# A change to a kernel

A Trainium2 kernel in raw Bass. Each change is traced through the code before it is run; then its result is given, and at the end why.

## The inputs

From the reference program:

~~~python
D_MODEL = 2048
BATCH = 1
SEQ = 256
DEPTH = 1
N_MIXERS = 3
GRID_W = 64
BRANCH_W = D_MODEL
NORM_EPS = 1e-6
POOL_WINDOWS = (2, 4, 8, 16)
N_POOL_GROUPS = 4
POOL_GROUP_DIM = BRANCH_W // N_POOL_GROUPS
GLA_HEADS = 4
GLA_KEY_W = D_MODEL // 2
GLA_VAL_W = BRANCH_W
GLA_DK = GLA_KEY_W // GLA_HEADS
GLA_DV = GLA_VAL_W // GLA_HEADS
GLA_LOWRANK = 16
GLA_TAU = 16.0
GLA_CHUNK = 64
ATTN_HEAD_DIM = 128
ATTN_HEADS = BRANCH_W // ATTN_HEAD_DIM
ATTN_KV_HEADS = 4
ATTN_GROUP = ATTN_HEADS // ATTN_KV_HEADS
ATTN_Q_W = ATTN_HEADS * ATTN_HEAD_DIM
ATTN_KV_W = ATTN_KV_HEADS * ATTN_HEAD_DIM
ATTN_BLOCK = 128
ROPE_AXIS_DIM = ATTN_HEAD_DIM // 2
ROPE_THETA = 10000.0
DEPTH_2 = 2
CHUNK = 64
N_MIXERS_2 = 2
EPS = 1e-6
A_HEADS = 16
A_HEAD_DIM = 128
A_INNER = A_HEADS * A_HEAD_DIM
CONV_K = 4
B_HEADS = 16
B_HEAD_DIM = 128
B_INNER = B_HEADS * B_HEAD_DIM
LEFT_CHUNKS = 8
BAND = (LEFT_CHUNKS + 1) * CHUNK
REL_CLIP = 256
_drawn_inputs = setup_inputs
def setup_inputs(seed=0):
    out = dict(first_inputs(seed))
    for name, value in second_inputs(seed + 1).items():
        if name != "x":
            out[name + "_2"] = value
    return out
def setup_inputs(seed=0):
    import zlib
    import numpy as np
    out = dict(_drawn_inputs(seed))
    spreads = {}
    factors = {'b_mod': 3.402,
     'norm_w_2': 3.201,
     'a_out_norm_w_2': 5.351,
     'b_q_norm_w_2': 8.0,
     'b_k_norm_w_2': 8.0}
    for name, (base, spread) in spreads.items():
        noise = np.random.default_rng([zlib.crc32(name.encode()), seed]).standard_normal(out[name].shape)
        drawn = base * np.exp(spread * noise) if base else spread * noise
        out[name] = __import__('jax').numpy.asarray(drawn.astype(out[name].dtype))
    for name, factor in factors.items():
        out[name] = (out[name] * factor).astype(out[name].dtype)
    return out
~~~

## The kernel

This version passes the check below. Parts that the changes do not touch are left out, as marked.

~~~python
from contextlib import ExitStack
import numpy as np
import concourse.bass as bass
from concourse import mybir
F32 = mybir.dt.float32
F32R = mybir.dt.float32r
ACT = mybir.ActivationFunctionType
ALU = mybir.AluOpType
P = 128
D = 2048
T = 256
KT = D // P
GC = 512
GM = GC // P
SLAB_K = 2
SLABS = KT // SLAB_K
RAW_SLOTS = 4
HL_SLOTS = 8
AHEAD = 15
EPS = 1e-6
HEADS = 16
CHUNK = 64
BATCH = 4
WINDOWS = (2, 4, 8, 16)
PAD = 8
REL = 2 * T + 1
MASKED = -3e38
MOD_SLOTS = 4
U_SLOTS = 8
REACH = T // 2 + PAD
PAIRS = BATCH * (T + P)
GATES = 2 * KT
G_GRP, G_WOUT, G_A, G_AOUT, G_B, G_BOUT, G_END = 0, 4, 8, 24, 28, 44, 48
GRP_SLABS = GM // SLAB_K
HALF_SLABS = SLABS // 2
N_GRP = 4 * SLABS
N_GATE = 14
U_PIECES = 2 * KT
N_WOUT = N_GRP + 4 * GRP_SLABS
N_SLABS = N_WOUT + (G_END - G_WOUT) * SLABS
SLAB_J = 4
HALF = GC // 2
PLAIN = (0, 1, 2, 3, 4, 5, 6, 7)
SPLIT = (0, 1, 2, 4, 5, 6, 3, 7)
U_GRP = 0
U_WOUT = U_GRP + 4
U_A = U_WOUT + 2 * (G_A - G_WOUT)
U_AOUT = U_A + 2 * (G_AOUT - G_A)
U_B = U_AOUT + 2 * (G_B - G_AOUT)
U_BOUT = U_B + 7 * 4
O_H = KT
O_Z = O_H + 4
O_A = O_Z + KT
O_AO = O_A + 4
O_B = O_AO + KT
T_A = O_Z
T_B = T_A + 4
V_BMOD, V_PSC, V_FG, V_NW0, V_NW1, V_CONV = 0, 48, 64, 80, 96, 112
V_ONW, V_QNW, V_KNW, V_ALOG, V_DTB, V_END = 304, 305, 306, 307, 323, 339
C_ID, C_GT, C_ONE, C_UP, C_BD, C_M1, C_M2, C_END = 0, 128, 256, 384, 640, 768, 896, 1024
class Num:
    def __init__(self, c, var=None, mul=0):
        self.c, self.var, self.mul = c, var, mul
    def __add__(self, k):
        return Num(self.c + k, self.var, self.mul)
    def times(self, k):
        return Num(self.c * k, self.var, self.mul * k)
    @property
    def v(self):
        return self.c if self.var is None or self.mul == 0 else self.var * self.mul + self.c
class Own:
    def __init__(self, main):
        self.main, self.count, self.steps, self.loop_of = main, {}, [], None
    def also(self, sem):
        self.count[sem.name] = self.count.get(sem.name, Num(0)) + 1
        return sem
    def up(self, sem):
        self.also(sem)
        self.steps.append((sem, self.count[sem.name]))
        return sem
    def last(self, k=1):
        sem, n = self.steps[-k]
        return sem, n.v
    def reset(self):
        self.steps = [(self.main, self.count[self.main.name])]
    def enter(self, i, per):
        for s, k in per.items():
            self.count[s.name] = Num(self.count.get(s.name, Num(0)).c, i, k)
        self.loop_of = (dict(self.count), per)
        self.reset()
    def leave(self, times):
        was, per = self.loop_of
        rose = {n: self.count[n].c - was.get(n, Num(0)).c for n in self.count}
        told = {s.name: k for s, k in per.items()}
        assert {n: k for n, k in rose.items() if k} == told, (rose, told)
        for n in self.count:
            self.count[n] = Num(was[n].c + was[n].mul * times)
        self.reset()
def unit_of(g):
    if g < G_WOUT:
        return U_GRP + g
    if g < G_B:
        return U_WOUT + 2 * (g - G_WOUT)
    if g >= G_BOUT:
        return U_BOUT + 2 * (g - G_BOUT)
    i, k = divmod(g - G_B, 4)
    return U_B + 7 * i + (0, 2, 4, 5)[k]
def low_of(g, h):
    if g < G_AOUT:
        return 2 * (g - G_A) + h + 1
    i, k = divmod(g - G_B, 4)
    return 2 * (G_AOUT - G_A) + 6 * i + (0, 2, None, 4)[k] + h + 1
def first_half(g):
    return slab_of(Num(g)).c + (7 if g in (G_WOUT, G_A, G_AOUT, G_B, G_BOUT) else 4)
def slab_of(g):
    return g.times(SLABS) + (N_WOUT - G_WOUT * SLABS)
def scale_at(kt):
    return kt if kt < 5 else kt + 4 + (kt > 6)
def shift_at(kt):
    return 5 + kt if kt < 4 else 11 if kt == 4 else 16 + kt
GATE_SLOT = [k % 4 for k in range(28)] + [4, 5, 2, 3]
MOD_SLOT = [i % 4 for i in range(26)] + [4 + i % 2 for i in range(6)]
def gate_behind(n):
    if N_GATE <= n < N_GATE + 27:
        nine, k = divmod(n - N_GATE, 9)
        return 2 + 8 * nine + k if k < 8 else None
    return {9: 0, 11: 1, 47: 26, 48: 27, 49: 28, 50: 29, 52: 30, 53: 31}.get(n)
def mod_use(i):
    return MOD_SLOT[:i].count(MOD_SLOT[i])
def mod_before(i):
    return max(k for k in range(i) if MOD_SLOT[k] == MOD_SLOT[i])
def program(nc, weights, mod_w, x_t, c_d, vecs_d, consts_d, window_d, w_ab_d, bias_d, out_d):
    ctx = ExitStack()
    with ctx:
        top = [nc.sbuf_base + (-nc.sbuf_base) % 64]
        def at(name, shape, dtype, offset=None):
            size = int(np.prod(shape[1:])) * 4
            if offset is None:
                offset = top[0]
                top[0] += size + (-size) % 32
            return nc.alloc_sbuf_tensor_at(name, shape, dtype, offset=offset)
        def sem(name):
            return ctx.enter_context(nc.semaphore(name))
# ... lines 144 to 218 left out
        acc = ctx.enter_context(nc.psum_tensor("acc", [P, 2, 4 * T], F32))
        misc = ctx.enter_context(nc.psum_tensor("misc", [P, 2048], F32))
# ... lines 221 to 224 left out
        def tiles(t, n=4, w=T):
            return t[:, 0:n * w].rearrange("p (k t) -> p k t", k=n)
        def products_of(u):
            by = acc[:, u % 2].rearrange("p (m s t) -> p m s t", m=2, s=2)
            return by[:, :, 0], by[:, :, 1]
        def half_of(t, h):
            return t[:, 2 * T * h:2 * T * (h + 1)].rearrange("p (k t) -> p k t", k=2)
        def half_to(g, h):
            c = g - G_A
            if g >= G_B:
                return half_of((t0, k_s, None, t1)[(g - G_B) % 4], h)
            if c < 8:
                return half_of(t4, h)
            return vo[:, 4 * (c - 8) + 2 * h:4 * (c - 8) + 2 * h + 2] if c < 12 else half_of(gate_z[c - 12], h)
        l_d = [nc.dram_tensor(f"l{k}_d", (P, HEADS * w), F32).ap() for k, w in ((0, T), (1, P))]
        a_d = [nc.dram_tensor(f"a{k}_d", (P, HEADS * w), F32).ap() for k, w in ((0, T), (1, P))]
        bias_x = nc.dram_tensor("bias_x", (P, HEADS * T), F32).ap()
        x_d = nc.dram_tensor("x_d", (P, KT, T), F32).ap()
# ... lines 243 to 257 left out
        s_u = [sem(f"s_u{i}") for i in range(U_SLOTS)]
        s_u_used = [sem("s_u_used0"), sem("s_u_used1")]
        s_hu = sem("s_hu")
        s_u_sum = sem("s_u_sum")
# ... lines 262 to 273 left out
        s_stat = sem("s_stat")
        s_root = sem("s_root")
        s_var2 = sem("s_var2")
        s_x1 = sem("s_x1")
# ... lines 278 to 345 left out
        def _(sp):
            sp.dma_start(c_all[:], c_d.to_broadcast([P, D])).then_inc(s_c, 16)
            sp.dma_start(vecs[:], vecs_d).then_inc(s_vec, 16)
            def mod_block(i):
                if 4 <= i < 26 or i >= 28:
                    sp.wait_ge(s_mod_used, mod_before(i) + 1)
                elif i >= 26:
                    sp.wait_ge(s_pool, 2 if i == 26 else 4)
                slot = MOD_SLOT[i]
                to = mod_ring[:, slot] if slot < MOD_SLOTS else mod_late[:, slot - MOD_SLOTS]
                sp.dma_start(to, mod_w[i]).then_inc(s_mod[slot], 16)
            def u_piece(kt, half):
                slot = 2 * (kt % 4) + half
                if kt >= 4:
                    sp.wait_ge(s_u_used[half], kt - 3)
                row = (2 * kt + half) * P
                sp.dma_start(u_ring[:, slot], weights[row:row + P, :]).then_inc(s_u[slot], 16)
            def land(q, slot):
                sp.dma_start(raw[:, slot], weights[bass.ds((q + U_PIECES).times(P).v, P), :]
                             ).then_inc(s_raw[slot], 16)
            def piece(q):
                if q >= RAW_SLOTS:
                    sp.wait_ge(s_lo, q - RAW_SLOTS + 1)
                land(Num(q), q % RAW_SLOTS)
# ... lines 370 to 396 left out
            def slabs_between(a, b):
                with sp.Fori(a // 4, b // 4) as i:
                    for k in range(4):
                        sp.wait_ge(s_lo, Num(k - 3, i, 4).v)
                        land(Num(k, i, 4), k)
# ... lines 402 to 415 left out
            def x_again(j):
                pool.dma_start(xres[:, 4 * j:4 * j + 4], x_t[:, 4 * j:4 * j + 4]).then_inc(s_x_again[j], 16)
# ... lines 418 to 424 left out
                elif slot in GATE_SLOT[:k]:
                    pool.wait_ge(s_gate, max(m for m in range(k) if GATE_SLOT[m] == slot) + 1)
                else:
                    pool.wait_ge(s_pool, 4)
                row = (U_PIECES + N_SLABS + k) * P
                pool.dma_start(gate_tiles[slot], weights[row:row + P, :]).then_inc(s_gate_in[slot], 16)
                if k == 29:
                    for j in (0, 1):
                        pool.wait_ge(s_gate, 25 + j)
                        x_again(j)
            for j in (2, 3):
                pool.wait_ge(s_gate, 29 + j)
                x_again(j)
            pool.wait_ge(s_opnd, O_Z)
            pool.dma_start(ab_raw[:], w_ab_d.rearrange("p k c -> p (k c)")).then_inc(s_ab, 16)
            up = consts[:, C_UP:C_UP + T]
            up_tile = up[:, 0:P].unsqueeze(1).to_broadcast([P, BATCH, P])
            pool.wait_ge(s_ab_dve, 6)
            def decay_rows(i):
                for h in range(BATCH):
                    for b, w, at_ in ((0, T, h * T), (1, P, BATCH * T + h * P)):
                        col = b * HEADS + BATCH * i + h
                        pool.tensor_scalar(gu_t[:, at_:at_ + w], up[:, 0:w], decay[:, col:col + 1], None, ALU.mult
                                           ).then_inc(s_gu, 1)
            decay_rows(0)
            pool.wait_ge(s_opnd, O_A)
            pool.wait_ge(s_sq, 4 + 20)
            pool.dma_start(x_d, xres[:]).then_inc(s_xd, 16)
            for i in range(4):
                if i:
                    for k in range(2):
                        pool.wait_ge(s_ld[k], 16 * i)
                        pool.wait_ge(s_ad[k], 16 * i)
                pool.wait_ge(s_e, i + 1)
                for view in (dec_t[:, 0:BATCH * T].rearrange("p (h t) -> p h t", h=BATCH)[:, :, 0:P],
                             dec_t[:, BATCH * T:PAIRS].rearrange("p (h t) -> p h t", h=BATCH)):
                    pool.tensor_tensor(view, view, up_tile, ALU.mult).then_inc(s_em, 1)
                if i < 3:
                    pool.wait_ge(s_dm, i + 1)
                    decay_rows(i + 1)
                for tile, done, dst, sems in ((l_t, s_l, l_d, s_ld), (a_t, s_a, a_d, s_ad)):
                    pool.wait_ge(done, i + 1)
                    pool.dma_start(dst[0][:, BATCH * T * i:BATCH * T * (i + 1)], tile[:, 0:BATCH * T]
                                   ).then_inc(sems[0], 16)
                    pool.dma_start(dst[1][:, BATCH * P * i:BATCH * P * (i + 1)], tile[:, BATCH * T:PAIRS]
                                   ).then_inc(sems[1], 16)
            for k in range(2):
                pool.wait_ge(s_ld[k], 64)
            for k in range(2):
                pool.wait_ge(s_ad[k], 64)
            pool.wait_ge(s_xd, 16)
            block_mask = consts[:, C_BD:C_BD + P].rearrange("p (b t) -> p b t", b=4)
            def dense(out, compact, j):
                o = out[:, 0:8 * P].rearrange("p (n b t) -> p n b t", n=8, b=4)
                c = compact[:, 8 * j:8 * j + 8].unsqueeze(2).to_broadcast([P, 8, 4, 32])
                pool.tensor_tensor(o, c, block_mask.unsqueeze(1).to_broadcast([P, 8, 4, 32]), ALU.mult
                                   ).then_inc(s_dense, 1)
            def off_diagonal(col):
                mask = consts[:, col:col + P].unsqueeze(1).to_broadcast([P, BATCH, P])
                for half in range(2):
                    src = (l_x[:, 0:BATCH * T].rearrange("p (h t) -> p h t", h=BATCH)[:, :, 0:P] if half == 0 else
                           l_x[:, BATCH * T:PAIRS].rearrange("p (h t) -> p h t", h=BATCH))
                    out = t2[:, half * BATCH * P:(half + 1) * BATCH * P].rearrange("p (h t) -> p h t", h=BATCH)
                    pool.tensor_tensor(out, src, mask, ALU.mult).then_inc(s_dense, 1)
            for j in range(4):
                for k, (a, b) in enumerate(((0, BATCH * T), (BATCH * T, PAIRS))):
                    if j and k == 0:
                        pool.wait_ge(s_solve_pe, 8 * j - 2)
                    w = b - a
                    pool.dma_start(l_x[:, a:b], l_d[k][:, w * j:w * (j + 1)]).then_inc(s_lx[k], 16)
                for k in range(2):
                    pool.wait_ge(s_lx[k], 16 * (j + 1))
                off_diagonal(C_M1)
                if j == 0:
                    pool.wait_ge(s_inv, 1)
                    dense(t1, xc, 0)
                    pool.wait_ge(s_inv, 2)
                else:
                    pool.wait_ge(s_solve_pe, 8 * j - 1)
                dense(t0, yc, j)
                if j:
                    pool.wait_ge(s_solve_pe, 8 * j)
                for k, (a, b) in enumerate(((0, BATCH * T), (BATCH * T, PAIRS))):
                    w = b - a
                    pool.dma_start(a_x[:, a:b], a_d[k][:, w * j:w * (j + 1)]).then_inc(s_ax[k], 16)
                pool.wait_ge(s_solve_pe, 8 * j + 1)
                off_diagonal(C_M2)
                if j < 3:
                    pool.wait_ge(s_solve_pe, 8 * j + 3)
                    dense(t1, xc, j + 1)
            pool.dma_start(bias_x.rearrange("p (h s) -> h p s", h=HEADS),
                           bass.AP(tensor=bias_d.tensor, offset=bias_d.offset + P, ap=[[REL, HEADS], [-1, P], [1, T]])
                           ).then_inc(s_bx, 16)
            pool.wait_ge(s_solve_pe, 32)
            pool.dma_start(xres[:], x_d).then_inc(s_xb, 16)
            for j in range(4):
                if j:
                    pool.wait_ge(s_biased, j)
                else:
                    pool.wait_ge(s_x1, 5)
                    pool.wait_ge(s_bx, 16)
                pool.dma_start(t4[:], bias_x[:, BATCH * T * j:BATCH * T * (j + 1)]).then_inc(s_bias, 16)
        @block.tensor
        def _(pe):
            def by_channel(out, kt, end, wh, wl, xh, xl):
                for m in range(GM):
                    to = out[:, m * T:(m + 1) * T]
                    ch = slice(m * P, (m + 1) * P)
                    nc.tensor.matmul(to, wh[:, ch], xh, start=kt == 0 and m % 2 == 0, stop=False,
                                     skip_group_check=True)
                    nc.tensor.matmul(to, wh[:, ch], xl, start=False, stop=False, skip_group_check=True)
                    last = nc.tensor.matmul(to, wl[:, ch], xh, start=False, stop=end and m % 2 == 1,
                                            skip_group_check=True)
                return last
            def by_token(out, kt, end, wh, wl, xh, xl):
                for half in range(2):
                    to, t = out[:, half * GC:(half + 1) * GC], slice(half * P, (half + 1) * P)
                    nc.tensor.matmul(to, xh[:, t], wh, start=kt == 0, stop=False)
                    nc.tensor.matmul(to, xh[:, t], wl, start=False, stop=False)
                    last = nc.tensor.matmul(to, xl[:, t], wh, start=False, stop=end)
                return last
            def group(free, n0, par, slot0, hi, lo, kt0=0, slabs=SLABS, ready=None,
                      fillers=None, products=by_channel):
                if free is not None:
                    pe.wait_ge(s_free, free.v)
                for s in range(slabs):
                    slot = (slot0 + s) % HL_SLOTS
                    pe.wait_ge(s_lo, (n0 + (s + 1)).v)
                    for kk in range(SLAB_K):
                        kt = s * SLAB_K + kk
                        if ready and (kt == 0 or ready(kt) != ready(kt - 1)):
                            pe.wait_ge(s_opnd, ready(kt))
                        row = slice(kk * GC, (kk + 1) * GC)
                        last = products(acc[:, par], kt, kt == slabs * SLAB_K - 1, w_hi[:, slot, row],
                                        w_lo[:, slot, row], hi[:, kt0 + kt], lo[:, kt0 + kt])
                    last.then_inc(s_used, 1)
                    if fillers and s in fillers:
                        fillers[s]()
            def joined(g, op, ready=None, fillers=None, order=PLAIN):
                n0, u0 = slab_of(Num(g)).c, unit_of(g)
                for s in range(SLABS):
                    h, part = divmod(order[s], HALF_SLABS)
                    u, slot = u0 + h, (n0 + s) % HL_SLOTS
                    if part == 0:
                        pe.wait_ge(s_free, u - 1)
                    pe.wait_ge(s_lo, n0 + s + 1)
                    for kk in range(SLAB_J):
                        kt = part * SLAB_J + kk
                        if ready and h == 0 and (kt == 0 or ready(kt) != ready(kt - 1)):
                            pe.wait_ge(s_opnd, ready(kt))
                        for m in range(2):
                            to = acc[:, u % 2, m * GC:(m + 1) * GC]
                            ch = slice(kk * HALF + m * P, kk * HALF + (m + 1) * P)
                            nc.tensor.matmul(to, w_hi[:, slot, ch], op[:, kt], start=kt == 0, stop=False,
                                             skip_group_check=True)
                            last = nc.tensor.matmul(to[:, 0:T], w_lo[:, slot, ch], op[:, kt, 0:T], start=False,
                                                    stop=kt == KT - 1, skip_group_check=True)
                    last.then_inc(s_used, 1)
                    if fillers and s in fillers:
                        fillers[s]()
            def partition_sums(src, out, first=True, last=True):
                for k in range(4):
                    ins = nc.tensor.matmul(out, ones, src[:, k * T:(k + 1) * T],
                                           start=first and k == 0, stop=last and k == 3)
                if last:
                    ins.then_inc(s_stat, 1)
            def bank(b):
                return acc[:, b // 2, b % 2 * GC:(b % 2 + 1) * GC] if b < 4 else misc[:, (b - 4) * GC:(b - 3) * GC]
            def pair_of_banks(j):
                return acc[:, j] if j < 2 else misc[:, (j - 2) * 2 * GC:(j - 1) * 2 * GC]
            def u_part(kt, j):
                for half in range(2):
                    last = nc.tensor.matmul(bank(2 * j + half), vo[:, kt, half * P:(half + 1) * P],
                                            u_ring[:, 2 * (kt % 4) + j // 2, j % 2 * GC:(j % 2 + 1) * GC],
                                            start=kt == 0, stop=kt == KT - 1, skip_group_check=True)
                return last
            def u_ready(kt, half):
                pe.wait_ge(s_u[2 * (kt % 4) + half], 16 * (kt // 4 + 1))
            def u_first(kt):
                pe.wait_ge(s_hu, kt + 1)
                u_ready(kt, 0)
                u_part(kt, 0)
                u_part(kt, 1).then_inc(s_u_used[0], 1)
            def row_sums():
                pe.wait_ge(s_con, 16)
                pe.wait_ge(s_sums, 1)
                for half in range(2):
                    for k in range(4):
                        at_ = 2 * GC + T + half
                        nc.tensor.matmul(misc[:, at_:at_ + 1], t0[:, k * T + half * P:k * T + (half + 1) * P],
                                         ones[:, 0:1], start=k == 0, stop=k == 3)
                partition_sums(t0, misc[:, 2 * GC:2 * GC + T])
            def pool_windows(j):
                if j == 0:
                    pe.wait_ge(s_window, 16)
                pe.wait_ge(s_utok, j + 1)
                out = pair_of_banks(j)
                for m in range(GM):
                    ch = slice(m * P, (m + 1) * P)
                    nc.tensor.matmul(out[:, m * T:m * T + REACH], u_tok[:, j, 0, ch], window[:, j, 0],
                                     start=m % 2 == 0, stop=False, skip_group_check=True)
                    last = nc.tensor.matmul(out[:, (m + 1) * T - REACH:(m + 1) * T], u_tok[:, j, 1, ch],
                                            window[:, j, 1], start=False, stop=m % 2 == 1, skip_group_check=True)
                last.then_inc(s_pool, 1)
            for kt in range(4):
                u_first(kt)
                u_ready(kt, 1)
                u_part(kt, 2)
            row_sums()
            u_first(4)
            pe.wait_ge(s_root, 1)
            for kt in range(4):
                u_part(kt, 3).then_inc(s_u_used[1], 1)
            u_ready(4, 1)
            u_part(4, 2)
            u_part(4, 3).then_inc(s_u_used[1], 1)
            for kt in range(5, KT - 2):
                u_first(kt)
                u_ready(kt, 1)
                u_part(kt, 2)
                u_part(kt, 3).then_inc(s_u_used[1], 1)
            pe.wait_ge(s_hu, KT)
            for j in range(4):
                if j == 3:
                    pool_windows(0)
                for kt in (KT - 2, KT - 1):
                    if j % 2 == 0:
                        u_ready(kt, j // 2)
                    last = u_part(kt, j)
                    if j % 2 and kt == KT - 2:
                        last.then_inc(s_u_used[j // 2], 1)
                last.then_inc(s_u_sum, 1)
            for j in range(1, 4):
                pool_windows(j)
            def g_half(part, j):
                if part == 0:
                    pe.wait_ge(s_pooled, j + 1)
                for s in range(HALF_SLABS):
                    n = (part * 4 + j) * HALF_SLABS + s
                    slot = n % HL_SLOTS
                    pe.wait_ge(s_lo, n + 1)
                    for kk in range(SLAB_K):
                        kt = part * KT // 2 + s * SLAB_K + kk
                        if j == 0:
                            pe.wait_ge(s_opnd, kt + 1)
                        row = slice(kk * GC, (kk + 1) * GC)
                        last = by_channel(pair_of_banks(j), kt, kt == KT - 1, w_hi[:, slot, row], w_lo[:, slot, row],
                                          a_hi[:, kt], a_lo[:, kt])
                    last.then_inc(s_used, 1)
            for part in range(2):
                for j in range(4):
                    g_half(part, j)
            for j in range(4):
                if j < 2:
                    pe.wait_ge(s_silu_g, j + 1)
                group(Num(G_GRP + j - 1) if j > 1 else None, Num(N_GRP + j * GRP_SLABS), j % 2, j * GRP_SLABS,
                      b_hi, b_lo, kt0=4 * j, slabs=GRP_SLABS)
            def early_sums():
                pe.wait_ge(s_sums, 4)
                partition_sums(t3, misc[:, 0:T], last=False)
                pe.wait_ge(s_sums, 5)
                partition_sums(t4, misc[:, 512:512 + T], last=False)
            for j in range(4):
                joined(G_WOUT + j, a_op, ready=None if j else lambda kt: O_H + kt // 4 + 1,
                       fillers={6: early_sums} if j == 3 else None, order=PLAIN if j else SPLIT)
            def last_sums():
                pe.wait_ge(s_sq, 4 + 16)
                partition_sums(t0, misc[:, 0:T], first=False)
                pe.wait_ge(s_sq, 4 + 20)
                partition_sums(t1, misc[:, 512:512 + T], first=False)
            def operand_b(kt):
                return O_Z + kt + 1
            def pairs(lhs, rhs, done, also=None):
                for h in range(BATCH):
                    k = h * T
                    nc.tensor.matmul(misc[:, k:k + T], lhs(h, 0), rhs(h, 0, T), start=True, stop=also is None)
                    if also:
                        nc.tensor.matmul(misc[:, k + P:k + T], also, rhs(h, 1, P), start=False, stop=True)
                    k = BATCH * T + h * P
                    last = nc.tensor.matmul(misc[:, k:k + P], lhs(h, 1), rhs(h, 1, P), start=True, stop=True)
                last.then_inc(done, 1)
            def head_sums(n, src, at_=0):
                pe.wait_ge(s_sq2, n.v)
                for h in range(BATCH):
                    last = nc.tensor.matmul(misc[:, at_ + h * T:at_ + (h + 1) * T], ones, src[:, h * T:(h + 1) * T],
                                            start=True, stop=True)
                last.then_inc(s_nrm, 1)
            def split_sums(n):
                pe.wait_ge(s_ones, 1)
                pe.wait_ge(s_sql, n.v)
                for h in range(BATCH):
                    out, of = misc[:, h * T:(h + 1) * T], slice(h * T, (h + 1) * T)
                    nc.tensor.matmul(out, ones_r[:], sq_hi[:, of], start=True, stop=False)
                    last = nc.tensor.matmul(out, ones_r[:], sq_lo[:, of], start=False, stop=True)
                last.then_inc(s_nrm, 1)
            def query_sums(i):
                if i:
                    pe.wait_ge(s_a, i)
                head_sums(Num(2 * i + 1), t2)
            def log_decays(i):
                pe.wait_ge(s_rinv, 2 * i + 1)
                pe.wait_ge(s_gu, 8 * i + 8)
                later = consts[:, C_GT:C_GT + P]
                def rhs(h, half, w):
                    k = h * T if half == 0 else BATCH * T + h * P
                    return gu_t[:, k:k + w]
                pairs(lambda h, half: later, rhs, s_dm, also=ones)
            def key_products(i, q, done):
                def rhs(h, half, w):
                    return q[:, h * T + half * P:h * T + half * P + w]
                pairs(lambda h, half: k_n[:, h * T + half * P:h * T + half * P + P], rhs, done)
            def key_key(i):
                pe.wait_ge(s_qkn, 2 * i + 2)
                key_products(i, k_n, s_kk)
            def key_query(i):
                pe.wait_ge(s_l, i + 1)
                key_products(i, q_n, s_qk)
            def decay_and_beta():
                pe.wait_ge(s_ab_lo, 1)
                pe.wait_ge(s_opnd, operand_b(KT - 1))
                for kt in range(KT):
                    wh, wl = (w[:, kt * 2 * HEADS:(kt + 1) * 2 * HEADS] for w in (ab_hi, ab_lo))
                    out = misc[0:2 * HEADS, 1536:1536 + T]
                    nc.tensor.matmul(out, wh, b_hi[:, kt], start=kt == 0, stop=False)
                    nc.tensor.matmul(out, wh, b_lo[:, kt], start=False, stop=False)
                    last = nc.tensor.matmul(out, wl, b_hi[:, kt], start=False, stop=kt == KT - 1)
                last.then_inc(s_ab_mm, 1)
            joined(G_A, b_op, ready=operand_b, fillers={4: last_sums, 6: decay_and_beta}, order=SPLIT)
            def decay_and_beta_by_token():
                pe.wait_ge(s_ab_dve, 1)
                for half in range(2):
                    at_ = 1536 + half * 2 * HEADS
                    last = nc.tensor.transpose(misc[:, at_:at_ + 2 * HEADS],
                                               ab_c[0:2 * HEADS, half * P:(half + 1) * P],
                                               ident[0:2 * HEADS, 0:2 * HEADS])
                last.then_inc(s_ab_mm, 1)
            for i in range(4):
                g = G_A + 1 + 2 * i
                fill = {5: lambda: query_sums(i), 7: lambda: log_decays(i)}
                if i == 0:
                    fill[0] = decay_and_beta_by_token
                else:
                    fill[2] = lambda: key_query(i - 1)
                joined(g, b_op, fillers=fill)
                joined(g + 1, b_op, fillers={
                    3: lambda: head_sums(Num(2 * i + 2), t2), 6: lambda: key_key(i)})
            for k in range(9, 12):
                joined(G_A + k, b_op, fillers={2: lambda: key_query(3)} if k == 9 else None)
            def tile_of(t, half, h):
                k = (half * BATCH + h) * P
                return t[:, k:k + P]
            def eight(bank, lhs, rhs):
                for half in range(2):
                    for h in range(BATCH):
                        k = 1024 * bank + (half * BATCH + h) * P
                        last = nc.tensor.matmul(misc[:, k:k + P], tile_of(lhs, half, h), tile_of(rhs, half, h),
                                                start=True, stop=True)
                return last
            def value(j, h, half):
                return vo[:, BATCH * j + h, half * P:(half + 1) * P]
            def solve(j, step):
                done = None
                if step == 0:
                    pe.wait_ge(s_dense, 6 * j + 3)
                    if j:
                        pe.wait_ge(s_solve_act, 6 * j)
                    done = eight(0, t2, t1)
                elif step == 1:
                    pe.wait_ge(s_solve_act, 6 * j + 1)
                    pe.wait_ge(s_dense, 6 * j + 4)
                    eight(1, t3, t0)
                    done = eight(0, t0, t3)
                elif step == 2:
                    pe.wait_ge(s_solve_dve, 3 * j + 1)
                    pe.wait_ge(s_dense, 6 * j + 6)
                    pe.wait_ge(s_vt, j + 1)
                    eight(0, t2, t1)
                    for h in range(BATCH):
                        for half in range(2):
                            k = 1024 + h * T + half * P
                            done = nc.tensor.transpose(misc[:, k:k + P], value(j, h, half), ident)
                elif step == 3:
                    pe.wait_ge(s_solve_act, 6 * j + 3)
                    done = eight(1, t3, t0)
                elif step == 4:
                    pe.wait_ge(s_solve_dve, 3 * j + 2)
# ... lines 811 to 840 left out
            def early_sums_b():
                pe.wait_ge(s_sums, 7)
                partition_sums(t3, misc[:, 0:T], last=False)
# ... lines 844 to 847 left out
            def last_sums_b():
                pe.wait_ge(s_sq, 24 + 4)
                partition_sums(t0, misc[:, 0:T], first=False)
            def root_by_token():
                pe.wait_ge(s_root, 4)
                for half in range(2):
                    last = nc.tensor.matmul(misc[:, 512 + half:513 + half], r1[:, half * P:(half + 1) * P],
                                            ident[:, 0:1], start=True, stop=True)
                last.then_inc(s_rt, 1)
            def turn(c, i, mul):
                return Num(c + i * mul)
            def scores(i):
                pe.wait_ge(s_bn, turn(2, i, 2).v)
                for h in range(BATCH):
                    k = h * T
                    nc.tensor.matmul(misc[:, k:k + T], t2[:, k + P:k + T], t0[:, k:k + T], start=True, stop=True)
                    at_ = BATCH * T + h * P
                    last = nc.tensor.matmul(misc[:, at_:at_ + P], t2[:, k:k + P], t0[:, k:k + P],
                                            start=True, stop=True)
                last.then_inc(s_score, 1)
            def transposed(i):
                pe.wait_ge(s_pn, turn(1, i, 1).v)
                for h in range(BATCH):
                    k, at_ = h * T, BATCH * T + h * P
                    nc.tensor.transpose(misc[:, k:k + P], p_t[:, at_:at_ + P], ident)
                    nc.tensor.transpose(misc[:, k + P:k + T], p_t[:, k:k + P], ident)
                    last = nc.tensor.transpose(misc[:, at_:at_ + P], p_t[:, k + P:k + T], ident)
                last.then_inc(s_pt, 1)
# ... lines 876 to 886 left out
            def key_value_gate(i):
                g = G_B + 4 * i + 1
                joined(g, b_op, fillers={3: lambda: split_sums(turn(1, i, 2))})
                u = unit_of(g + 1)
                group(Num(u - 1), slab_of(Num(g + 1)), u % 2, 0, b_hi, b_lo, products=by_token, fillers={
                    3: lambda: split_sums(turn(2, i, 2)), 6: lambda: scores(i)})
                joined(g + 2, b_op, fillers={4: lambda: transposed(i), 6: lambda: attended(i)})
# ... lines 894 to 902 left out
        def wide(t, k0=0):
            return t[:, k0:k0 + 4].rearrange("p k t -> p (k t)")
        def halves_of_pairs():
            return (1, 0, T), (0, BATCH * T, P)
        @block.scalar
        def _(act):
# ... lines 909 to 921 left out
            def round_tiles(out, src, ready, bias=None):
                act.wait_ge(s_tmp, ready)
                if bias is None:
                    ins = nc.scalar.activation(out, src, ACT.Copy)
                else:
                    ins = nc.scalar.activation(out, src, ACT.Identity, bias=bias)
                ins.then_inc(own.up(s_rnd), 1)
            def round_scaled(out, src, scale):
                nc.scalar.activation(out, src, ACT.Copy, scale=scale).then_inc(own.up(s_rnd), 1)
            def rsqrt(out, src, done, scale=1.0, power=0.0):
                nc.scalar.activation(out, src, ACT.Ln, bias=eps, scale=scale).then_inc(own.up(s_act), 1)
                act.wait_ge(*own.last())
                nc.scalar.activation(out, out, ACT.Exp, bias=power, scale=-0.5).then_inc(own.up(done), 1)
            def low_half(g, h):
                act.wait_ge(s_used, slab_of(Num(g + 1)).c if h else first_half(g))
                nc.scalar.activation(half_to(g, h), products_of(unit_of(g) + h)[1], ACT.Copy
                                     ).then_inc(own.up(s_low), 1)
            def modulated(kt):
                act.wait_ge(s_mod_used, scale_at(kt) + 1)
                if kt % 4 == 0:
                    act.wait_ge(s_x[kt // 4], 16)
                nc.scalar.activation(vo[:, kt], xres[:, kt], ACT.Copy, scale=modv[:, KT + kt:KT + kt + 1]
                                     ).then_inc(own.up(s_hu), 1)
            def squares(j):
                act.wait_ge(s_x[j], 16)
                if j == 3:
                    act.wait_ge(s_dve, 2)
                nc.scalar.activation((t0, t1, t2, t1)[j][:, 0:4 * T], wide(xres, 4 * j), ACT.Square
                                     ).then_inc(own.up(s_sq), 1)
            def operand_a(kt):
                round_tiles(a_hi[:, kt], tiles(t2)[:, kt % 4], kt + 1, bias=modv[:, kt:kt + 1])
            def u_by_token(j):
                act.wait_ge(s_u_sum, j + 1)
                for half in range(2):
                    src = acc[:, j] if j < 2 else misc[:, (j - 2) * 2 * GC:(j - 1) * 2 * GC]
                    nc.scalar.activation(u_tok[:, j, half], src[:, half * GC:(half + 1) * GC], ACT.Copy,
                                         scale=roots[:, T + half:T + half + 1]
                                         ).then_inc(own.up(s_utok if half else s_act), 1)
            def pooled_hi(j):
                act.wait_ge(s_pool, j + 1)
                if j == 0:
                    act.wait_ge(s_mod_used, shift_at(10))
                src = acc[:, j] if j < 2 else misc[:, (j - 2) * 2 * GC:(j - 1) * 2 * GC]
                nc.scalar.activation(b_hi[:, 4 * j:4 * j + 4], tiles(src), ACT.Copy).then_inc(own.up(s_pool_hi), 1)
            def gate_g(j):
                act.wait_ge(s_used, 4 * HALF_SLABS + HALF_SLABS * (j + 1))
                src = acc[:, j] if j < 2 else misc[:, (j - 2) * 2 * GC:(j - 1) * 2 * GC]
                nc.scalar.activation(wide(vo, 4 * j), src, ACT.Silu).then_inc(own.up(s_silu_g), 1)
# ... lines 970 to 976 left out
            act.wait_ge(s_stat, 1)
            rsqrt(roots[:], misc[:, 2 * GC:2 * GC + T + 2], s_root, scale=1.0 / D)
            modulated(5)
            operand_a(0)
# ... lines 981 to 1014 left out
            for j in range(4):
# ... lines 1016 to 1032 left out
                if j == 3:
                    hi_parts(n, 4)
                    act.wait_ge(s_stat, 2)
                    rsqrt(r1, misc[:, 0:T], s_root, scale=1.0 / D)
                    act.wait_ge(s_var2, 1)
                    rsqrt(r2[:], r2[:], s_root, scale=1.0 / D)
                    hi_parts(n + 4, 3)
                    low_half(G_A, 0)
# ... lines 1041 to 1063 left out
            def norm_inputs(c):
                act.wait_ge(s_taps, c + 1)
                if c:
                    act.wait_ge(s_qkn, c)
                nc.scalar.activation(t1[:, 0:4 * T], t0[:, 0:4 * T], ACT.Silu).then_inc(own.up(s_act), 1)
                act.wait_ge(*own.last())
                nc.scalar.activation(t2[:, 0:4 * T], t1[:, 0:4 * T], ACT.Square).then_inc(own.up(s_sq2), 1)
            def roots_of_sums(c, power):
                act.wait_ge(s_nrm, c + 1)
                rsqrt(t3[:], misc[:, 0:1024], s_rinv, power=power)
            def packed_blocks(i):
                act.wait_ge(s_l, i + 1)
                for half, k0, w in ((0, 0, T), (1, BATCH * T, P)):
                    for b in range(4):
                        q = slice(32 * b, 32 * b + 32)
                        of = l_t[q, k0:k0 + BATCH * w].rearrange("p (h t) -> p h t", h=BATCH)[:, :, q]
                        at_ = 8 * i + 4 * half
                        nc.scalar.activation(l_c[q, at_:at_ + 4], of, ACT.Copy).then_inc(own.up(s_lc), 1)
# ... lines 1082 to 1114 left out
            def first_tap_v(v):
                act.wait_ge(s_scaled, 9 + v)
                act.wait_ge(*own.last())
                for m in range(GM):
                    col = V_CONV + 16 * (8 + v) + 4 * m + 3
                    nc.scalar.activation(tiles(taps_v)[:, m], vo[:, 4 * v + m], ACT.Copy, scale=vecs[:, col:col + 1]
                                         ).then_inc(own.up(s_tap), 1)
            def silu_v(v):
                act.wait_ge(s_taps, 9 + v)
                nc.scalar.activation(wide(vo, 4 * v), taps_v[:], ACT.Silu).then_inc(own.up(s_vt), 1)
# ... lines 1125 to 1178 left out
            for j in range(4):
# ... lines 1180 to 1188 left out
                if j == 3:
                    hi_parts(n, 3)
                    act.wait_ge(s_stat, 4)
                    rsqrt(r1, misc[:, 0:T], s_root, scale=1.0 / D)
                    hi_parts(n + 3, 3)
                    act.wait_ge(s_rt, 1)
# ... lines 1195 to 1259 left out
        def _(dve):
            own = Own(s_lo)
            def summed(tile, weight, col, start, out, done):
                nc.vector.tensor_tensor_reduce(out=tile, in0=tile, in1=weight, scale=1.0, scalar=start,
                                               op0=ALU.mult, op1=ALU.add, accum_out=out
                                               ).then_inc(own.up(done), 1)
# ... lines 1266 to 1275 left out
            def lo_parts(n, count):
                for k in range(count):
# ... lines 1278 to 1282 left out
                    if m.var is None and m.c < HL_SLOTS:
                        if m.c < HL_SLOTS - 2:
                            dve.wait_ge(s_u_used[m.c % 2], KT - 3 + m.c // 2)
                        else:
                            dve.wait_ge(s_u_sum, 2 if m.c % 2 == 0 else 4)
# ... lines 1288 to 1293 left out
            def lo_tiles(out_lo, src, hi, rounded, bias=None):
                dve.wait_ge(s_rnd, rounded)
                if bias is None:
                    ins = nc.vector.tensor_tensor(out_lo, src, hi.bitcast(F32), ALU.subtract)
                else:
                    ins = nc.vector.scalar_tensor_tensor(out=out_lo, in0=src, scalar=bias, in1=hi.bitcast(F32),
                                                         op0=ALU.add, op1=ALU.subtract)
                ins.then_inc(own.up(s_opnd), 1)
            def lo_scaled(kt, scales, col, rounded):
                dve.wait_ge(s_rnd, rounded)
                nc.vector.scalar_tensor_tensor(out=b_lo[:, kt], in0=xres[:, kt], scalar=scales[:, col + kt:col + kt + 1],
                                               in1=b_hi[:, kt].bitcast(F32), op0=ALU.mult, op1=ALU.subtract
                                               ).then_inc(own.up(s_opnd), 1)
            def add(out, in0, in1, op=ALU.add, done=None):
                nc.vector.tensor_tensor(out, in0, in1, op).then_inc(own.up(done or s_dve), 1)
            def scaled(out, src, scalar, row, done=None):
                nc.vector.scalar_tensor_tensor(out=out, in0=src, scalar=scalar, in1=row,
                                                       op0=ALU.mult, op1=ALU.mult
                                                           ).then_inc(own.up(done or s_dve), 1)
            def evicted_half(g, h, root, done=None):
                out = half_to(g, h)
                dve.wait_ge(*own.last())
                dve.wait_ge(s_low, low_of(g, h))
                nc.vector.tensor_tensor(out, products_of(unit_of(g) + h)[0], out, ALU.add).then_inc(own.up(s_free), 1)
                dve.wait_ge(*own.last())
                nc.vector.tensor_tensor(out, out, root.unsqueeze(1).to_broadcast([P, 2, T]), ALU.mult
                                        ).then_inc(own.up(done or s_dve), 1)
            def half_done(g, h):
                dve.wait_ge(*own.last())
                dve.wait_ge(s_used, slab_of(Num(g + 1)).c if h else first_half(g))
            def mod_column(i, col):
                slot = MOD_SLOT[i]
                dve.wait_ge(s_mod[slot], 16 * (mod_use(i) + 1))
                tile = mod_ring[:, slot] if slot < MOD_SLOTS else mod_late[:, slot - MOD_SLOTS]
                summed(tile, silu_b[:], col, vecs[:, V_BMOD + col:V_BMOD + col + 1], modv[:, col:col + 1], s_mod_used)
            def scale_column(kt):
                mod_column(scale_at(kt), KT + kt)
            def shift_column(kt):
                mod_column(shift_at(kt), kt)
            def normed(kt):
                if kt == 0:
                    dve.wait_ge(s_root, 1)
                if kt >= 4:
                    dve.wait_ge(s_opnd, kt - 3)
                scaled(tiles(t2)[:, kt % 4], xres[:, kt], modv[:, KT + kt:KT + kt + 1], r1, s_tmp)
            def operand_a(kt):
                dve.wait_ge(s_mod_used, shift_at(kt) + 1)
                lo_tiles(a_lo[:, kt], tiles(t2)[:, kt % 4], a_hi[:, kt], kt + 1, bias=modv[:, kt:kt + 1])
            def pooled_lo(j):
                dve.wait_ge(s_pool_hi, j + 1)
                src = acc[:, j] if j < 2 else misc[:, (j - 2) * 2 * GC:(j - 1) * 2 * GC]
                nc.vector.tensor_tensor(b_lo[:, 4 * j:4 * j + 4], tiles(src), b_hi[:, 4 * j:4 * j + 4].bitcast(F32),
                                        ALU.subtract).then_inc(own.up(s_pooled), 1)
            def add_squares(j):
                dve.wait_ge(s_sq, j + 1)
                if j > 1:
                    dve.wait_ge(*own.last())
                add(t0[:, 0:4 * T], t0[:, 0:4 * T], (t0, t1, t2, t1)[j][:, 0:4 * T], done=s_sums if j == 3 else None)
# ... lines 1352 to 1440 left out
            for j in range(4):
# ... lines 1442 to 1450 left out
                if j == 3:
                    lo_parts(n, 4)
                    dve.wait_ge(s_root, 2)
                    dve.wait_ge(s_stat, 3)
                    add(r2[:], misc[:, 512:512 + T], r1, ALU.mult)
                    dve.wait_ge(*own.last())
                    add(r2[:], r2[:], r1, ALU.mult, done=s_var2)
                    dve.wait_ge(s_root, 3)
                    add(r2[:], r2[:], r1, ALU.mult)
                    dve.wait_ge(*own.last())
# ... lines 1461 to 1474 left out
            ab = misc[:, 1536:1600].rearrange("p (a h) -> p a h", a=2)
            halves = [ab_t[:, k].rearrange("p (a h) -> p a h", a=2) for k in range(5)]
            def steps_begun():
                dve.wait_ge(s_ab_mm, 2)
                dtb = vecs[:, V_DTB:V_DTB + HEADS].unsqueeze(1).to_broadcast([P, 2, HEADS])
                add(halves[0], ab[:, :, 0:HEADS], dtb, done=s_ab_dve)
                dve.wait_ge(*own.last())
                nc.vector.tensor_scalar(ab_t[:, 1], ab_t[:, 0], -1.0, None, ALU.mult).then_inc(own.up(s_ab_dve), 1)
                dve.wait_ge(*own.last())
                add(ab_t[:, 1], ab_t[:, 0], ab_t[:, 1], ALU.min, done=s_ab_dve)
            def steps_ended():
# ... lines 1486 to 1493 left out
                nc.vector.scalar_tensor_tensor(
                    out=decay[:].rearrange("p (a h) -> p a h", a=2), in0=halves[0], scalar=-1.0,
                    in1=ab_t[:, 4, 0:HEADS].unsqueeze(1).to_broadcast([P, 2, HEADS]), op0=ALU.mult, op1=ALU.mult
                        ).then_inc(own.up(s_ab_dve), 1)
# ... lines 1498 to 1509 left out
            def pair_products(i, out, done):
                for h in range(BATCH):
                    for half, k, w in ((0, h * T, T), (1, BATCH * T + h * P, P)):
                        last = (h, half) == (BATCH - 1, 1)
                        col = half * HEADS + BATCH * i + h
                        scaled(out[:, k:k + w], misc[:, k:k + w], beta[:, col:col + 1], dec_t[:, k:k + w],
                               done=done if last else None)
            def evicted(c, h):
                of_k = s_scaled_k if c in (1, 3, 5, 7) else None
                evicted_half(G_A + c, h, r2[:], (s_scaled if c < 12 else s_zr) if h else of_k)
            def normed_heads(c, out):
                dve.wait_ge(s_rinv, c + 1)
                add(out[:], t1[:, 0:4 * T], t3[:], ALU.mult, done=s_qkn)
            def query_products(i):
                dve.wait_ge(s_qk, i + 1)
                pair_products(i, a_t, s_a)
            def identity_blocks():
                dve.wait_ge(*own.last())
                nc.vector.memset(inv[:], 0.0).then_inc(own.up(s_dve), 1)
                dve.wait_ge(*own.last())
                flat = inv[:].rearrange("p a b -> p (a b)")
                nc.vector.memset(flat[:, 0:1024:33], 1.0).then_inc(own.up(s_dve), 1)
# ... lines 1532 to 1563 left out
            def invert(s):
                below = 31 - s
                tmp = prod[:, 0:below * (s + 1)].rearrange("p (t c) -> p t c", t=below)
                row = inv[:, s, 0:s + 1].unsqueeze(1).to_broadcast([P, below, s + 1])
                col = blk[:, s, s + 1:32].unsqueeze(2).to_broadcast([P, below, s + 1])
                dve.wait_ge(*own.last())
                add(tmp, col, row, ALU.mult)
                dve.wait_ge(*own.last())
                add(inv[:, s + 1:32, 0:s + 1], inv[:, s + 1:32, 0:s + 1], tmp, ALU.subtract)
# ... lines 1573 to 1585 left out
            def start_of_inverses():
                dve.wait_ge(s_lc, 32)
                nc.vector.transpose(blk[:].rearrange("p s t -> p t s"), l_c[:].rearrange("p n t -> p t n")
                                    ).then_inc(own.up(s_dve), 1)
# ... lines 1590 to 1598 left out
            def residual(j):
                for kt in range(4 * j, 4 * j + 4):
                    scaled(xres[:, kt], xres[:, kt], vecs[:, V_FG + kt:V_FG + kt + 1], r1, done=s_res)
# ... lines 1602 to 1610 left out
            V_TAPS = {(G_A + 11, 0): (0, range(GM))}
# ... lines 1612 to 1614 left out
            ROWS = {G_A + 8: (0, 1, 2, 3, 4, 5, 6, 8, 10), G_A + 9: (10, 12, 14, 16, 18, 20, 22, 24, 25),
# ... lines 1616 to 1653 left out
            for j in range(4):
# ... lines 1655 to 1666 left out
                else:
                    lo_parts(n, 7)
                    dve.wait_ge(s_root, 4)
                    evicted_half(G_B, 0, r1)
                    lo_parts(n + 7, 1)
            def by_head(t, k, w):
                return t[:, k:k + BATCH * w].rearrange("p (h s) -> p h s", h=BATCH)
# ... lines 1674 to 1757 left out
def slabs(m, groups):
    k = m.shape[0]
    cols = np.stack([m[:, c:c + GC] for c in groups])
    s = cols.reshape(len(groups), k // (SLAB_K * P), SLAB_K, P, GC).transpose(0, 1, 3, 2, 4)
    return s.reshape(-1, P, SLAB_K * GC)
def joined_slabs(m, c, order=PLAIN):
    s = m[:, c:c + GC].reshape(HALF_SLABS, SLAB_J, P, 2, HALF).transpose(3, 0, 2, 1, 4)
    return s.reshape(SLABS, P, SLAB_J * HALF)[list(order)]
def joined_stage(m, columns):
    return np.concatenate([joined_slabs(m, c, PLAIN if k else SPLIT) for k, c in enumerate(columns)])
def channels(v):
    return v.reshape(-1, P).T
# ... lines 1770 to 1789 left out
def build_mod(i):
    blocks = i["w_mod"][0][:, :2 * D].T.reshape(2, KT, P, D)
    order = sorted([(scale_at(k), 1, k) for k in range(KT)] + [(shift_at(k), 0, k) for k in range(KT)])
    return np.stack([blocks[which, k] for _, which, k in order])
def build_window():
    w = np.zeros((4, T, T), np.float32)
    for j, width in enumerate(WINDOWS):
        for t in range(T):
            a, b = max(t - width // 2, 0), min(t + width // 2, T)
            w[j, a:b, t] = 1.0 / (b - a)
            w[j, t, t] -= 1.0
    return np.stack([w[:, :P, :REACH], w[:, P:, T - REACH:]], axis=1).transpose(2, 0, 1, 3)
def build_vecs(i, order_a):
    conv = i["a_conv_w_2"][0]
    conv = np.stack([conv[:, c + P * m:c + P * (m + 1)] for c in order_a[:12] for m in range(GM)])
    rows = [i["a_a_log_2"][0], i["a_dt_bias_2"][0]]
    return np.concatenate([
        channels(i["b_mod"][0]), channels(i["pool_scale"][0]), channels(i["final_norm_g"]),
        channels(i["norm_w_2"][0]), channels(i["norm_w_2"][1]), conv.transpose(2, 0, 1).reshape(P, -1),
        i["a_out_norm_w_2"].T, i["b_q_norm_w_2"].T, i["b_k_norm_w_2"].T,
        *[np.broadcast_to(r, (P, r.size)) for r in rows]], axis=1)
def build_consts():
    r, c = np.arange(P)[:, None], np.arange(P)[None, :]
    one = np.ones((P, P))
    half, quarter = c // 64 == r // 64, c // 32 == r // 32
    return np.concatenate([r == c, r > c, one, r <= c, one, quarter, half & ~quarter, ~half],
                          axis=1).astype(np.float32)
def kernel(**inputs):
# ... lines 1818 to 1835 left out
    args = [nc.dram_tensor(k, v.shape, F32, kind="ExternalInput").ap() for k, v in arrays.items()]
    out = nc.dram_tensor("out", (P, KT, T), F32, kind="ExternalOutput").ap()
# ... lines 1838 to 1841 left out
~~~

## The check

Each version is built for the chip and then run in the instruction-level simulator with its race detector on. The run must end, and the outputs must be finite and agree with the reference within bounds. A version can fail by a data race, a semaphore race, a deadlock, NaN or inf, wrong values, a read of memory that it has not written, or a refusal by the build. The simulator fills memory that was never written with NaN and refuses most reads of bytes that still belong to an earlier tile. The race detector takes semaphore waits and drains, with what follows from them, as order. Queue order serves between TensorE's matmuls and transposes, except in the row-tile case below; on another engine it does not order a compute instruction's write after an earlier compute instruction's read, whatever the distance. It also counts as data races, when nothing orders them, two engines on one PSUM bank and 32-partition quadrant, reads included; two matmuls from different row tiles of one tiling mode into one bank and quadrant; and two Pool instructions in which different Q7 cores both read or both write the same 16 partitions, the cores being counted from each operand's start partition. A wait on an engine's compute instruction covers its earlier compute instructions. Most reads of SBUF or PSUM bytes last written under another tensor's name are refused, padding included.

## Change 1, to the kernel above

~~~diff
--- before.py
+++ after.py
@@ -592,8 +592,8 @@
                 return acc[:, b // 2, b % 2 * GC:(b % 2 + 1) * GC] if b < 4 else misc[:, (b - 4) * GC:(b - 3) * GC]
             def pair_of_banks(j):
                 return acc[:, j] if j < 2 else misc[:, (j - 2) * 2 * GC:(j - 1) * 2 * GC]
-            def u_part(kt, j):
-                for half in range(2):
+            def u_part(kt, j, halves=(0, 1)):
+                for half in halves:
                     last = nc.tensor.matmul(bank(2 * j + half), vo[:, kt, half * P:(half + 1) * P],
                                             u_ring[:, 2 * (kt % 4) + j // 2, j % 2 * GC:(j % 2 + 1) * GC],
                                             start=kt == 0, stop=kt == KT - 1, skip_group_check=True)
@@ -630,14 +630,15 @@
                 u_first(kt)
                 u_ready(kt, 1)
                 u_part(kt, 2)
+                u_part(kt, 3, (1,))
             row_sums()
             u_first(4)
-            pe.wait_ge(s_root, 1)
-            for kt in range(4):
-                u_part(kt, 3).then_inc(s_u_used[1], 1)
             u_ready(4, 1)
             u_part(4, 2)
-            u_part(4, 3).then_inc(s_u_used[1], 1)
+            u_part(4, 3, (1,))
+            pe.wait_ge(s_root, 1)
+            for kt in range(5):
+                u_part(kt, 3, (0,)).then_inc(s_u_used[1], 1)
             for kt in range(5, KT - 2):
                 u_first(kt)
                 u_ready(kt, 1)
~~~

### Trace

1. The diff has three places.
   - `u_part` gains `halves=(0, 1)`. It touches the half loop over `bank(2 * j + half)`, `vo`, and `u_ring` slot `2 * (kt % 4) + j // 2`.
   - In the first `for kt in range(4)` loop, `u_part(kt, 3, (1,))` is added before `row_sums()`. It touches one PSUM bank and the odd `u_ring` slots.
   - After `u_first(4)`, the lines `u_ready(4, 1)`, `u_part(4, 2)` and `u_part(4, 3, (1,))` now precede `pe.wait_ge(s_root, 1)`. A `range(5)` loop of `u_part(kt, 3, (0,)).then_inc(s_u_used[1], 1)` follows that wait.

2. New parameter. Calls with two arguments keep both halves, so `u_first`, the loop from 5 to 13 and the tail for kt 14 and 15 are unchanged. With `(1,)` or `(0,)` exactly one matmul is issued, `last` is bound, and `then_inc` attaches to a real instruction.

3. Do the early matmuls collide with `row_sums` or the root? For j=3, `bank(6)` is `misc[:, 1024:1536]` and `bank(7)` is `misc[:, 1536:2048]`. `row_sums` writes `misc[:, 1024:1280]` and columns 1280 and 1281. ScalarE reads `misc[:, 2 * GC:2 * GC + T + 2]`, that is 1024 to 1281. All of that lies in the bank of half 0. The added matmuls write only the next bank, 1536 to 2047. The Trainium skill states that a collision needs the same bank and quadrant, so a read of the one bank during a write of the other is allowed. This suspicion is closed by `half=1`.

4. Is accumulation intact in both banks? In the half-1 bank the order is kt=0 with `start=True`, then 1, 2, 3, 4, then 5 onward. In the half-0 bank, `row_sums` uses it first; kt=0 with `start=True` comes after the `s_root` wait, then 1 to 4. `s_root` rises on the Exp, which waits for the Ln that reads `misc`. Each bank gets one start, first among its matmuls, so the sums would be right.

5. Are the operands of the early matmuls in place? For kt=0 to 3, `u_first` waits `s_hu >= kt + 1`, covering `vo[:, kt]`, and `u_ready(kt, 1)` waits `s_u[2*kt+1] >= 16`. The added read uses slot 2*kt+1, the one `u_part(kt, 2)` reads. Both operands are legal as before.

6. Now the count of `s_u_used[1]` and the ring. SP's `u_piece` for kt=4, half=1 has slot = 2*(4%4)+1 = 1, and `if kt >= 4: sp.wait_ge(s_u_used[half], kt - 3)` asks `s_u_used[1] >= 1` before its DMA, which raises `s_u[1]` from 16 to 32.
   Before the change PE reached value 4 through `for kt in range(4): u_part(kt, 3).then_inc(s_u_used[1], 1)`, and only then ran `u_ready(4, 1)`.
   After it, walking PE: the first loop at kt=0..3 raises `s_u_used[0]` to 4 through `u_first`; the added `u_part(kt, 3, (1,))` carries no increment, so `s_u_used[1]` is 0. `row_sums` raises `s_stat`.

7. Next is `u_first(4)`. It needs `s_hu >= 5` and `s_u[0] >= 32`; piece (4, 0) waits `s_u_used[0] >= 1`, which holds. Its increment makes `s_u_used[0]` 5.

8. Then `u_ready(4, 1)` is `pe.wait_ge(s_u[1], 16 * (4 // 4 + 1))`, so `s_u[1] >= 32`. Can anything supply it? Piece (0, 1) gave 16. Piece (4, 1) stands behind `s_u_used[1] >= 1`. The printed increments of `s_u_used[1]` are the `range(5)` loop, the loop from 5, and the kt=14 tail, all later in PE's stream than this wait. PE waits for SP's piece, and SP's piece waits for PE. The `s_root` wait is never reached by PE, so a finished root does not help.

9. Could an unseen line break the cycle? The calls of `u_piece` are among left-out lines, but its wait is printed inside the function. `s_u_used` counts matmuls that read the ring, and all PE readers are printed. `lo_parts` only waits on it in the lines shown. No printed line raises it earlier.

10. Remaining places: from kt=5 on the old pairing of release and piece is kept, with `s_u_used[1]` meant to be 5 after the new loop. That count would agree, but it is never reached.

11. Weighing: banks, starts and operands hold. The reordered `u_ready(4, 1)` precedes every release of odd slots, a cycle that holds on every schedule. The forecast is a hang with PE at `s_u[1] >= 32` and SP at `s_u_used[1] >= 1`.

Verdict before the run: it deadlocks (chance of passing: 2 in 100).

### Result

The version deadlocked.

~~~text
DeadlockException: Deadlock detected!
simulate(): machine quiescent with 44 timeline(s) still parked — deadlock:
  core 0 I-10703: parked on SemWait { wait: SyncWait { sync_type: semaphore, id: 115, ant_name: Some("s_mod2"), wait_mode: sem_ge_imm, wait_value: Some(48), wait_reg: None }, receive_overhead_ns: 7 }
  core 0 I-148: parked on SemWait { wait: SyncWait { sync_type: semaphore, id: 140, ant_name: Some("s_u_used1"), wait_mode: sem_ge_imm, wait_value: Some(1), wait_reg: None }, receive_overhead_ns: 0 }
  core 0 I-428: parked on SemWait { wait: SyncWait { sync_type: semaphore, id: 142, ant_name: Some("s_u_sum"), wait_mode: sem_ge_imm, wait_value: Some(1), wait_reg: None }, receive_overhead_ns: 8 }
  core 0 I-738: parked on SemWait { wait: SyncWait { sync_type: semaphore, id: 132, ant_name: Some("s_u1"), wait_mode: sem_ge_imm, wait_value: Some(32), wait_reg: None }, receive_overhead_ns: 29 }
[cut]
~~~

## Trying a fix

Steps 6 and 8 found it. In the message, I-738 on s_u1 for 32 is u_ready(4, 1), and I-148 on s_u_used1 for 1 is u_piece(4, 1). The slot-1 release needs both halves of j = 3, so it must precede u_ready(4, 1).

~~~diff
--- before.py
+++ after.py
@@ -634,10 +634,10 @@
             row_sums()
             u_first(4)
+            pe.wait_ge(s_root, 1)
+            for kt in range(4):
+                u_part(kt, 3, (0,)).then_inc(s_u_used[1], 1)
             u_ready(4, 1)
             u_part(4, 2)
-            u_part(4, 3, (1,))
-            pe.wait_ge(s_root, 1)
-            for kt in range(5):
-                u_part(kt, 3, (0,)).then_inc(s_u_used[1], 1)
+            u_part(4, 3).then_inc(s_u_used[1], 1)
             for kt in range(5, KT - 2):
                 u_first(kt)
~~~

The four releases now come before u_ready(4, 1), each after the last read of its slot, so piece (4, 1) can land. s_u_used[1] still reaches 5. The early half-1 matmuls stay ahead of row_sums in a bank that neither row_sums nor the root touches, each bank starting once at kt = 0. The remaining risk is a left-out access to misc[:, 1536:2048] before the root, which seems unlikely. Chance of passing: 94 in 100.

The patched version passed the check.

The pass confirms that releasing slots before `u_ready(4, 1)` ends the deadlock and that the left-out lines raise no objection to the early half-1 matmuls for kt 0 to 3; the patched version was not run on a chip. The patch cures the fault. It gives up the part of the change that put kt = 4 before the root. By the printed wait for a count of 1, moving the kt = 0 release alone, with the `s_root` wait ahead of it, would already let piece (4, 1) load; that version was not run.

## Why change 1 failed

The rule comes from the code: a refill's wait must not depend on a release issued later in the queue that waits for the refill. Before the change, `for kt in range(4):` with its increments stood ahead of `u_ready(4, 1)` and protected it. A chip would hang too, since its queues wait on the same semaphores; the Trainium skill's page "Debugging Trainium Hangs" lists unsatisfiable semaphore waits as a cause.

The trace in hindsight. The forecast was right. Steps 6 to 8 decided it, and they hold: the parked waits carry exactly the values worked out there. Step 9 leaned on left-out lines for the calls of `u_piece`; I-148 settles that a wait on `s_u_used1` for 1 was reached and stayed unmet. The bank split of step 3 and the start order of step 4 stay in the patched version for kt 0 to 3, and that version passed, so the simulator raised no objection to them.

To carry over. When a change delays the increment that releases a ring slot, find the first wait in the same queue for a refill of that slot, and check that the release the refill needs is issued before it.
